# A change to a kernel

A Trainium2 kernel in Tile for eight cores. Each change is traced through the code before it is run; then its result is given, and at the end why.

## The inputs

From the reference program:

~~~python
D_MODEL = 2048
BATCH = 1
SEQ = 512
DEPTH = 1
CHUNK = 64
N_MIXERS = 2
N_RWKV = (DEPTH + N_MIXERS - 1) // N_MIXERS
N_MAMBA = DEPTH // N_MIXERS
RWKV_HEAD = 64
RWKV_HEADS = D_MODEL // RWKV_HEAD
LORA_DECAY = 96
LORA_ICLR = 96
LORA_VALUE = 64
LORA_GATE = 256
GN_EPS = 64e-5
SSM_INNER = 2 * D_MODEL
SSM_HEAD = 64
SSM_HEADS = SSM_INNER // SSM_HEAD
SSM_GROUPS = 8
SSM_HPG = SSM_HEADS // SSM_GROUPS
SSM_STATE = 128
SSM_CONV = 4
SSM_BC = SSM_GROUPS * SSM_STATE
SSM_CONV_DIM = SSM_INNER + 2 * SSM_BC
SSM_PROJ = SSM_INNER + SSM_CONV_DIM + SSM_HEADS
FFN_HIDDEN = 5504
FFN_CONV = 3
RMS_EPS = 1e-6
N_MOD = 6
kernel_name = "rwkv7_mamba2_convffn_sandwich_adaln_trunk"
~~~

The reference program's inputs, by name, type and shape, before any split over the cores:

~~~text
x: bfloat16 [1, 512, 2048]
c: bfloat16 [1, 2048]
ada_w: bfloat16 [2048, 12288]
ada_b: bfloat16 [12288]
ada_table: bfloat16 [1, 12288]
norm_mix_pre: bfloat16 [1, 2048]
norm_mix_post: bfloat16 [1, 2048]
norm_ffn_pre: bfloat16 [1, 2048]
norm_ffn_post: bfloat16 [1, 2048]
rwkv_mu: bfloat16 [1, 6, 2048]
rwkv_w_rkv: bfloat16 [1, 3, 2048, 2048]
rwkv_w0: bfloat16 [1, 2048]
rwkv_w1: bfloat16 [1, 2048, 96]
rwkv_w2: bfloat16 [1, 96, 2048]
rwkv_a0: bfloat16 [1, 2048]
rwkv_a1: bfloat16 [1, 2048, 96]
rwkv_a2: bfloat16 [1, 96, 2048]
rwkv_v0: bfloat16 [0, 2048]
rwkv_v1: bfloat16 [0, 2048, 64]
rwkv_v2: bfloat16 [0, 64, 2048]
rwkv_g1: bfloat16 [1, 2048, 256]
rwkv_g2: bfloat16 [1, 256, 2048]
rwkv_k_k: bfloat16 [1, 2048]
rwkv_k_a: bfloat16 [1, 2048]
rwkv_r_k: bfloat16 [1, 32, 64]
rwkv_ln_w: bfloat16 [1, 2048]
rwkv_ln_b: bfloat16 [1, 2048]
rwkv_w_o: bfloat16 [1, 2048, 2048]
ssm_w_in: bfloat16 [0, 2048, 10304]
ssm_conv_w: bfloat16 [0, 4, 6144]
ssm_conv_b: bfloat16 [0, 6144]
ssm_dt_bias: bfloat16 [0, 64]
ssm_a_log: bfloat16 [0, 64]
ssm_d: bfloat16 [0, 64]
ssm_norm: bfloat16 [0, 4096]
ssm_w_out: bfloat16 [0, 4096, 2048]
ffn_w_in: bfloat16 [1, 2048, 11008]
ffn_conv_w: bfloat16 [1, 3, 11008]
ffn_conv_b: bfloat16 [1, 11008]
ffn_w_out: bfloat16 [1, 5504, 2048]
~~~

## The kernel

This version passes the check below.

~~~python
from contextlib import ExitStack
import ml_dtypes
import numpy as np
import concourse.bass as bass
from concourse import mybir
F = mybir.dt.float32
BF = mybir.dt.bfloat16
A = mybir.AluOpType
ACT = mybir.ActivationFunctionType
GROUPS = [list(range(8))]
ALL = ("core_a", "core_b", "hbm")
D = 2048
T = 512
EXPM05 = 0.6065306597126334
PSUM = bass.MemoryType.PSUM
def input_shard_spec():
    c2 = (None, ALL)
    return {
        "norm_mix_pre": c2,
        "norm_mix_post": c2,
        "norm_ffn_pre": c2,
        "norm_ffn_post": c2,
        "rwkv_w_rkv": (None, None, None, ALL),
        "rwkv_w0": c2,
        "rwkv_w1": (None, None, ALL),
        "rwkv_w2": (None, None, ALL),
        "rwkv_a0": c2,
        "rwkv_a1": (None, None, ALL),
        "rwkv_a2": (None, None, ALL),
        "rwkv_g2": (None, None, ALL),
        "rwkv_k_k": c2,
        "rwkv_k_a": c2,
        "rwkv_r_k": (None, ALL, None),
        "rwkv_ln_w": c2,
        "rwkv_ln_b": c2,
        "rwkv_w_o": (None, ALL, None),
        "ffn_w_out": (None, ALL, None),
    }
def _consts():
    bf = ml_dtypes.bfloat16
    p = np.arange(128)
    ident = np.eye(128, dtype=np.float32)
    same = (p[:, None] // 32) == (p[None, :] // 32)
    strict = (same & (p[None, :] > p[:, None])).astype(np.float32)
    incl = (same & (p[None, :] >= p[:, None])).astype(np.float32)
    bd32 = same.astype(np.float32)
    ones_bd = ((p[:, None] // 64) == (p[None, :] // 64)).astype(np.float32)
    id64 = np.concatenate([np.eye(64), np.eye(64)], 0).astype(np.float32)
    cb = np.concatenate([ident, strict, incl, incl, ones_bd, ones_bd / 64.0, id64, ident - ones_bd / 64.0, strict.T], 1).astype(bf)
    i = p % 32
    j = np.arange(32)
    low = (i[:, None] > j[None, :]).astype(np.float32)
    up = (i[:, None] < j[None, :]).astype(np.float32)
    id32 = (i[:, None] == j[None, :]).astype(np.float32)
    cf = np.concatenate([low, up, id32, bd32, (p[:, None] // 8 == p[None, :] // 8) / float(D)], 1).astype(np.float32)
    sel = (p[None, :] % 8 == np.arange(8)[:, None]).astype(np.float32)
    return cb, cf, sel.astype(bf)
def kernel(tc, ins, outs):
    nc = tc.nc
    V, S, G, PE = nc.vector, nc.scalar, nc.gpsimd, nc.tensor
    out = outs[0]
    rid = nc.sync.partition_id()
    cb_np, cf_np, sel_np = _consts()
    cb_d = nc.inline_tensor(cb_np, name="cst_b")
    cf_d = nc.inline_tensor(cf_np, name="cst_f")
    sel_d = nc.inline_tensor(sel_np, name="cst_s")
    root = ExitStack()
    def pool(name, bufs=1, space=None, stack=root, side="left"):
        if space is None:
            return stack.enter_context(tc.tile_pool(name=name, bufs=bufs, side=side))
        return stack.enter_context(tc.tile_pool(name=name, bufs=bufs, space=space))
    with root:
        cp = pool("cst")
        cb = cp.tile([128, cb_np.shape[1]], BF, name="cb")
        cf = cp.tile([128, cf_np.shape[1]], F, name="cf")
        ident = cb[:, 0:128]
        m_k = cb[:, 128:512]
        ones_bd = cb[:, 512:640]
        mean_bd = cb[:, 640:768]
        id64 = cb[:, 768:832]
        cent_bd = cb[:, 832:960]
        low_bd = cb[:, 960:1088]
        up_bd = cb[:, 128:256]
        low, up, id32 = cf[:, 0:32], cf[:, 32:64], cf[:, 64:96]
        bd32 = cf[:, 96:224]
        pairm = cf[:, 224:352]
        seg = cp.tile([128, T], F, name="seg")
        G.memset(seg[:], 1.0)
        G.memset(seg[:, 0::32], 0.0)
        sel = cp.tile([8, 128], BF, name="sel")
        xr = cp.tile([128, 4, 256], BF, name="xr")
        frow = cp.tile([48, 128], BF, name="frow")
        st2 = cp.tile([128, 32], F, name="st2")
        crow = cp.tile([16, 128], BF, name="crow")
        nc.sync.dma_start(out=crow[:], in_=ins["c"].rearrange("o (k p) -> (o k) p", p=128))
        b20 = cp.tile([128, 3], F, name="b20")
        G.memset(b20[:, 0:1], 6.931471805599453)
        G.memset(b20[:, 1:2], 64e-5)
        G.memset(b20[:, 2:3], 1e-6)
        th = cp.tile([16, 128], F, name="th")
        S.activation(th[:], crow[:], ACT.Tanh, scale=0.5)
        ph = ExitStack()
        px = ExitStack()
        pps = ExitStack()
        pp = pool("prep", stack=pps)
        hp_ = pool("ph", stack=ph)
        xp = pool("px", stack=px, side="right")
        xs = [xp.tile([128, D], BF, name=f"x{tb}") for tb in range(4)]
        csl = xp.tile([16, 128], BF, name="csl")
        adab = xp.tile([1, 2, 256], BF, name="adab")
        adat = xp.tile([1, 2, 256], BF, name="adat")
        nrow = xp.tile([1, 256], BF, name="nrow")
        badd = xp.tile([1, 2, 256], F, name="badd")
        mrow = xp.tile([1, 2, 256], F, name="mrow")
        srow = xp.tile([1, 2, 256], F, name="srow")
        grow = xp.tile([8, 512], F, name="grow")
        st = xp.tile([128, 8], F, name="st")
        ada1 = xp.tile([128, 16, 2, 256], BF, name="ada1")
        ada_v = ins["ada_w"].rearrange("(k p) (j r c) -> r p k j c", p=128, j=6, r=8)
        bt = ins["ada_b"].rearrange("(j r c) -> r j c", j=6, r=8)
        tt_ = ins["ada_table"].rearrange("o (j r c) -> r o j c", j=6, r=8)
        nc.sync.dma_start(out=adab[:], in_=bt[bass.ds(rid, 1), 0:2, :])
        nc.sync.dma_start(out=adat[:], in_=tt_[bass.ds(rid, 1), :, 0:2, :].squeeze(0))
        nc.scalar.dma_start(out=cb[:], in_=cb_d[:])
        for q in range(4):
            for j in range(2):
                nc.sync.dma_start(
                    out=ada1[:, 4 * q : 4 * q + 4, j, :],
                    in_=ada_v[bass.ds(rid, 1), :, 4 * q : 4 * q + 4, j, :].squeeze(0),
                )
        nc.scalar.dma_start(out=nrow[:], in_=ins["norm_mix_pre"][:, :])
        for tb in range(4):
            nc.sync.dma_start(out=xs[tb][:], in_=ins["x"][0, tb * 128 : (tb + 1) * 128, :])
        vrow = cp.tile([128, 128], BF, name="vrow")
        G.memset(vrow[:], 0.0)
        nc.scalar.dma_start(out=vrow[0:96, :], in_=ins["rwkv_mu"].rearrange("o m (k p) -> (o m k) p", p=128))
        nc.scalar.dma_start(out=cf[:], in_=cf_d[:])
        lw = hp_.tile([128, 16, 96], BF, name="lw")
        lwm = hp_.tile([128, 16, 96], BF, name="lwm")
        G.memset(lw[:], 0.0)
        G.memset(lwm[:], 0.0)
        hT = hp_.tile([128, 16, 520], BF, name="hT")
        xx = hp_.tile([128, 16, T], BF, name="xx")
        G.memset(hT[:, :, 0:8], 0.0)
        nc.scalar.dma_start(out=lw[:, :, 0:12], in_=ins["rwkv_w1"][0].rearrange("(k p) n -> p k n", p=128))
        nc.scalar.dma_start(out=lw[:, :, 32:44], in_=ins["rwkv_a1"][0].rearrange("(k p) n -> p k n", p=128))
        g1v = ins["rwkv_g1"][0].rearrange("(k p) (h r i) -> r p k h i", p=128, h=2, r=8)
        for h in range(2):
            nc.sync.dma_start(out=lw[:, :, 64 + 16 * h : 80 + 16 * h], in_=g1v[bass.ds(rid, 1), :, :, h, :].squeeze(0))
        for i, n in enumerate(["rwkv_w0", "rwkv_a0", "rwkv_k_k", "rwkv_k_a", "rwkv_ln_w", "rwkv_ln_b"]):
            nc.scalar.dma_start(out=vrow[96 + 2 * i : 98 + 2 * i, :], in_=ins[n].rearrange("o (k p) -> (o k) p", p=128))
        nc.scalar.dma_start(out=vrow[108:110, :], in_=ins["rwkv_r_k"].rearrange("o (k h) c -> (o k) (h c)", k=2))
        w_rkv = hp_.tile([128, 3, 16, 256], BF, name="w_rkv")
        wv = ins["rwkv_w_rkv"][0].rearrange("j (k p) n -> j p k n", p=128)
        w2 = hp_.tile([96, 256], BF, name="w2")
        a2 = hp_.tile([96, 256], BF, name="a2")
        g2 = hp_.tile([128, 2, 256], BF, name="g2")
        for j in (1, 0, 2):
            for q in range(2):
                nc.sync.dma_start(out=w_rkv[:, j, 8 * q : 8 * q + 8, :], in_=wv[j, :, 8 * q : 8 * q + 8, :])
            if j == 1:
                nc.sync.dma_start(out=w2[:], in_=ins["rwkv_w2"][0])
                nc.sync.dma_start(out=a2[:], in_=ins["rwkv_a2"][0])
                nc.sync.dma_start(out=g2[:], in_=ins["rwkv_g2"][0].rearrange("(h p) n -> p h n", p=128))
        pb = ExitStack()
        ps_l = pool("ps_l", bufs=2, space=PSUM, stack=pb)
        pa = ExitStack()
        ps_a = pool("ps_a", space=PSUM, stack=pa)
        ps_t = pool("ps_t", bufs=2, space=PSUM, stack=pa)
        V.scalar_tensor_tensor(th[:], th[:], 1.0, crow[:], op0=A.add, op1=A.mult)
        V.tensor_scalar(csl[:], th[:], 0.5, None, op0=A.mult)
        pst = ps_a.tile([128, 256], BF, name="pst")
        PE.transpose(pst[:, 0:16], csl[:], ident[0:16, 0:16])
        cT = cp.tile([128, 16], BF, name="cT")
        V.tensor_copy(cT[:], pst[:, 0:16])
        pst2 = ps_a.tile([128, 256], BF, name="pst2")
        vT = cp.tile([128, 128], F, name="vT")
        PE.transpose(pst2[:, 0:96], vrow[0:96, :], ident[0:96, 0:96])
        V.tensor_copy(vT[:, 0:96], pst2[:, 0:96])
        muT = vT[:, 0:96].rearrange("p (m k) -> p m k", m=6)
        for off, m, w in ((0, 3, 12), (32, 4, 12), (64, 5, 32)):
            V.tensor_tensor(lwm[:, :, off : off + w], lw[:, :, off : off + w], muT[:, m, :].unsqueeze(2).broadcast_to([128, 16, w]), op=A.mult)
        g1ps = ps_a.tile([1, 512], F, name="g1ps")
        for k in range(16):
            PE.matmul(g1ps[:], lhsT=cT[:, k : k + 1], rhs=ada1[:, k, :, :].rearrange("p j c -> p (j c)"), start=(k == 0), stop=(k == 15))
        V.tensor_tensor(badd[:], adab[:], adat[:], op=A.add)
        V.tensor_tensor(mrow[:], g1ps[:].rearrange("p (j c) -> p j c", j=2), badd[:], op=A.add)
        V.scalar_tensor_tensor(srow[:, 0, :], mrow[:, 1, :], 1.0, nrow[:], op0=A.add, op1=A.mult)
        V.tensor_copy(srow[:, 1, :], mrow[:, 0, :])
        with tc.collective(replica_groups=GROUPS, shared_outs=[grow[:]], sems=1) as cc:
            inc = cc.remote_dma_broadcast_einops(
                grow[:], srow[:].rearrange("p j c -> p (j c)"), remote_sem=cc.sems[0], repeat="R p f -> S (R p) f")
            cc.wait_inc(cc.sems[0], inc, acquire=[grow[:]])
        for tb in range(4):
            jk = xx[:, 4 * tb : 4 * tb + 4, :].rearrange("p a b -> p (a b)")
            if tb % 2 == 0:
                S.activation(jk, xs[tb][:], ACT.Square, accum_out=st[:, tb : tb + 1])
            else:
                V.scalar_tensor_tensor(jk, xs[tb][:], 1.0, xs[tb][:], op0=A.mult, op1=A.mult, accum_out=st[:, tb : tb + 1])
            S.activation(st[:, 4 + tb : 5 + tb], st[:, tb : tb + 1], ACT.Sqrt, scale=1.0 / D, bias=b20[:, 2:3])
            V.reciprocal(st[:, 4 + tb : 5 + tb], st[:, 4 + tb : 5 + tb])
            V.tensor_scalar(xs[tb][:], xs[tb][:], st[:, 4 + tb : 5 + tb], None, op0=A.mult)
        gps = ps_a.tile([128, 2, 2, 8], F, name="pst")
        for j in range(2):
            for h in range(2):
                o = j * 256 + h * 128
                PE.transpose(gps[:, j, h, :], grow[:, o : o + 128], id32[0:8, 0:8])
        g1T = cp.tile([128, 2, 16], F, name="g1T")
        V.tensor_copy(g1T[:].rearrange("p j (r h) -> p j h r", h=2), gps[:])
        plo = ps_l.tile([96, T], F, name="pl")
        lsd = hp_.tile([96, T], BF, name="lsd")
        def lora1(k):
            PE.matmul(plo[:], lhsT=lw[:, k, :], rhs=hT[:, k, 8:520], start=(k == 0), stop=False)
            PE.matmul(plo[:], lhsT=lwm[:, k, :], rhs=xx[:, k, :], start=False, stop=(k == 15))
        for k in range(16):
            pt = ps_t.tile([128, T], BF, name="pt")
            for tb in range(4):
                PE.transpose(pt[:, tb * 128 : (tb + 1) * 128], xs[tb][:, k * 128 : (k + 1) * 128], ident)
            if k % 4:
                S.activation(hT[:, k, 8:520], pt[:], ACT.Identity, scale=g1T[:, 0, k : k + 1], bias=g1T[:, 1, k : k + 1])
            else:
                V.tensor_scalar(hT[:, k, 8:520], pt[:], g1T[:, 0, k : k + 1], g1T[:, 1, k : k + 1], op0=A.mult, op1=A.add)
            V.tensor_tensor(xx[:, k, :], hT[:, k, 7:519], hT[:, k, 8:520], op=A.subtract)
            if k > 1:
                lora1(k - 2)
        PE.transpose(pst2[:, 128:142], vrow[96:110, :], ident[96:110, 96:110])
        V.tensor_copy(vT[:, 96:110], pst2[:, 128:142])
        w0T, a0T, kkT, kaT, lnw, lnb, rkT = (vT[:, 96 + 2 * i : 98 + 2 * i] for i in range(7))
        hw0 = cp.tile([128, 2], F, name="hw0")
        V.tensor_scalar(hw0[:], w0T, 0.5, None, op0=A.mult)
        ha0 = cp.tile([128, 2], F, name="ha0")
        V.tensor_scalar(ha0[:], a0T, 0.5, None, op0=A.mult)
        omka = cp.tile([128, 2], F, name="omka")
        V.tensor_scalar(omka[:], kaT, -1.0, 1.0, op0=A.mult, op1=A.add)
        nka = cp.tile([128, 2], F, name="nka")
        V.tensor_scalar(nka[:], kaT, -1.0, None, op0=A.mult)
        pa.close()
        lora1(14)
        lora1(15)
        S.activation(lsd[0:12, :], plo[0:12, :], ACT.Tanh)
        V.tensor_copy(lsd[32:44, :], plo[32:44, :])
        S.activation(lsd[64:96, :], plo[64:96, :], ACT.Tanh, scale=0.5)
        V.tensor_scalar(lsd[64:96, :], lsd[64:96, :], 0.5, 0.5, op0=A.mult, op1=A.add)
        lgw = hp_.tile([96, T], BF, name="lgw")
        lga = hp_.tile([96, T], BF, name="lga")
        lgg = hp_.tile([128, 2, T], BF, name="lgg")
        with tc.collective(replica_groups=GROUPS, shared_outs=[lgw[:], lga[:], lgg[:]], sems=3) as cc:
            inc = cc.remote_dma_broadcast_einops(lgw[:], lsd[0:12, :], remote_sem=cc.sems[0], repeat="R i t -> S (R i) t")
            cc.wait_inc(cc.sems[0], inc, acquire=[lgw[:]])
            inc = cc.remote_dma_broadcast_einops(lga[:], lsd[32:44, :], remote_sem=cc.sems[1], repeat="R i t -> S (R i) t")
            cc.wait_inc(cc.sems[1], inc, acquire=[lga[:]])
            inc = cc.remote_dma_broadcast_einops(lgg[:], lsd[64:96, :], remote_sem=cc.sems[2], repeat="R (h i) t -> S (R i) h t", sizes={"h": 2})
            cc.wait_inc(cc.sems[2], inc, acquire=[lgg[:]])
        ld = pp.tile([128, 2, T], F, name="ld", tag="ld")
        aT = pp.tile([128, 2, T], BF, name="aT")
        gT = pp.tile([128, 2, T], BF, name="gT")
        rT = pp.tile([128, 2, T], BF, name="rT")
        kT = pp.tile([128, 2, T], BF, name="kT")
        vvT = pp.tile([128, 2, T], BF, name="vvT")
        mp = pool("mix", bufs=8, stack=ph)
        ps_r = pool("ps_r", bufs=2, space=PSUM, stack=pb)
        def project(j, dst):
            pr_ = [ps_r.tile([128, T], F, name=f"prk{c}") for c in range(2)]
            for k in range(16):
                t1 = mp.tile([128, T], BF, name="t1")
                if k % 2 == 0:
                    V.tensor_scalar(t1[:], xx[:, k, :], muT[:, j, k : k + 1], None, op0=A.mult)
                else:
                    S.activation(t1[:], xx[:, k, :], ACT.Copy, scale=muT[:, j, k : k + 1])
                V.tensor_tensor(t1[:], t1[:], hT[:, k, 8:520], op=A.add)
                for c in range(2):
                    PE.matmul(pr_[c][:], lhsT=w_rkv[:, j, k, c * 128 : (c + 1) * 128], rhs=t1[:], start=(k == 0), stop=(k == 15))
            for c in range(2):
                S.activation(dst[:, c, :], pr_[c][:], ACT.Copy)
        project(1, kT)
        for c in range(2):
            cs_ = slice(c * 128, (c + 1) * 128)
            pz = ps_l.tile([128, T], F, name="pl")
            PE.matmul(pz[:], lhsT=w2[:, cs_], rhs=lgw[:], start=True, stop=True)
            S.activation(ld[:, c, :], pz[:], ACT.Tanh, scale=0.5, bias=hw0[:, c : c + 1])
            pz = ps_l.tile([128, T], F, name="pl")
            PE.matmul(pz[:], lhsT=a2[:, cs_], rhs=lga[:], start=True, stop=True)
            S.activation(aT[:, c, :], pz[:], ACT.Tanh, scale=0.5, bias=ha0[:, c : c + 1])
            pz = ps_l.tile([128, T], F, name="pl")
            PE.matmul(pz[:], lhsT=g2[:, 0, cs_], rhs=lgg[:, 0, :], start=True, stop=False)
            PE.matmul(pz[:], lhsT=g2[:, 1, cs_], rhs=lgg[:, 1, :], start=False, stop=True)
            S.activation(gT[:, c, :], pz[:], ACT.Copy)
        V.tensor_scalar(ld[:], ld[:], 1.0, -0.5 * EXPM05, op0=A.add, op1=A.mult)
        V.tensor_scalar(aT[:], aT[:], -0.5, -0.5, op0=A.mult, op1=A.add)
        project(0, rT)
        project(2, vvT)
        pb.close()
        px.close()
        ph.close()
        late = ExitStack()
        lp = pool("late", stack=late, side="right")
        a2p = pool("ada2", bufs=8, stack=late, side="right")
        adab2 = lp.tile([1, 4, 256], BF, name="adab2")
        adat2 = lp.tile([1, 4, 256], BF, name="adat2")
        nrow2 = lp.tile([1, 3, 256], BF, name="nrow2")
        badd2 = lp.tile([1, 4, 256], F, name="badd2")
        srow2 = lp.tile([1, 4, 256], F, name="srow2")
        nc.sync.dma_start(out=adab2[:], in_=bt[bass.ds(rid, 1), 2:6, :])
        nc.sync.dma_start(out=adat2[:], in_=tt_[bass.ds(rid, 1), :, 2:6, :].squeeze(0))
        for i, n in enumerate(["norm_mix_post", "norm_ffn_pre", "norm_ffn_post"]):
            nc.sync.dma_start(out=nrow2[:, i, :], in_=ins[n][:, :])
        grow2 = cp.tile([8, 1024], F, name="grow2")
        gst = {}
        def late_gemv(i):
            if i > 3:
                return
            hf, kh_ = i // 2, i % 2
            if kh_ == 0:
                gst["ps"] = ps2.tile([1, 512], F, name="g2ps")
            for q in range(4 * kh_, 4 * kh_ + 4):
                at = a2p.tile([128, 2, 2, 256], BF, name="at")
                for j in range(2):
                    nc.sync.dma_start(out=at[:, :, j, :], in_=ada_v[bass.ds(rid, 1), :, 2 * q : 2 * q + 2, 2 + 2 * hf + j, :].squeeze(0))
                for k in range(2):
                    PE.matmul(
                        gst["ps"][:], lhsT=cT[:, 2 * q + k : 2 * q + k + 1], rhs=at[:, k, :, :].rearrange("p j c -> p (j c)"),
                        start=(q == 0 and k == 0), stop=(q == 7 and k == 1))
            if kh_ == 1:
                sl = slice(2 * hf, 2 * hf + 2)
                G.tensor_tensor(badd2[:, sl, :], adab2[:, sl, :], adat2[:, sl, :], op=A.add)
                V.tensor_tensor(badd2[:, sl, :], gst["ps"][:].rearrange("p (j c) -> p j c", j=2), badd2[:, sl, :], op=A.add)
        def late_post():
            G.tensor_tensor(srow2[:, 0, :], badd2[:, 0, :], nrow2[:, 0, :], op=A.mult)
            G.tensor_copy(srow2[:, 1, :], badd2[:, 1, :])
            G.tensor_tensor(srow2[:, 2, :], badd2[:, 2, :], nrow2[:, 1, :], op=A.mult)
            G.tensor_tensor(srow2[:, 2, :], srow2[:, 2, :], nrow2[:, 1, :], op=A.add)
            G.tensor_tensor(srow2[:, 3, :], badd2[:, 3, :], nrow2[:, 2, :], op=A.mult)
            with tc.collective(replica_groups=GROUPS, shared_outs=[grow2[:]], sems=1) as cc:
                inc = cc.remote_dma_broadcast_einops(
                    grow2[:], srow2[:].rearrange("p j c -> p (j c)"), remote_sem=cc.sems[0], repeat="R p f -> S (R p) f")
                cc.wait_inc(cc.sems[0], inc, acquire=[grow2[:]])
        grow2b = cp.tile([8, 1024], BF, name="grow2b")
        gmb = cp.tile([128, 4, 256], BF, name="gmb")
        fT = cp.tile([128, 48], F, name="fT")
        def late_rows(ps):
            V.tensor_copy(grow2b[:], grow2[:])
            for i in range(2):
                po = ps.tile([128, 512], F, name="p3")
                PE.matmul(po[:], lhsT=sel[:], rhs=grow2b[:, 512 * i : 512 * i + 512], start=True, stop=True)
                S.activation(gmb[:, 2 * i : 2 * i + 2, :], po[:].rearrange("p (a c) -> p a c", a=2), ACT.Copy)
            pf_ = ps.tile([128, 48], BF, name="p3")
            PE.transpose(pf_[:], frow[:], ident[0:48, 0:48])
            V.tensor_copy(fT[:], pf_[:])
        scs = ExitStack()
        sp = pool("scan", stack=scs)
        scs1 = ExitStack()
        sp1 = pool("scan1", stack=scs1, side="right")
        pc_ = ExitStack()
        ps1 = pool("ps1", bufs=2, space=PSUM, stack=pc_)
        ps2 = pool("ps2", bufs=1, space=PSUM, stack=pc_)
        psl = pool("psl", bufs=5, space=PSUM, stack=pc_)
        def big(name, dt=BF, p_=None):
            return (p_ or sp1).tile([128, 2, T], dt, name=name)
        arz = sp1.tile([128, 2, 2, 4, 2, 128], BF, name="arz")
        qz = sp.tile([128, 2, 2, T], BF, name="qz", tag="qz")
        mbd = sp.tile([128, 16, 2, 128], BF, name="mbd", tag="mbd")
        for par in range(2):
            o = slice(64 * (1 - par), 64 * (1 - par) + 64)
            G.memset(arz[o, par], 0.0)
        kk0, sq = big("kk0"), big("sq")
        for c in range(2):
            V.tensor_scalar(kk0[:, c, :], kT[:, c, :], kkT[:, c : c + 1], None, op0=A.mult)
        V.tensor_tensor(sq[:], kk0[:], kk0[:], op=A.mult)
        rn = sp1.tile([128, 2, T], F, name="rn")
        rnb = big("rnb")
        for c in range(2):
            pss = ps1.tile([128, T], F, name="p1")
            PE.matmul(pss[:], lhsT=ones_bd, rhs=sq[:, c, :], start=True, stop=True)
            V.tensor_scalar(rn[:, c, :], pss[:], 1e-24, None, op0=A.max)
        S.activation(rn[:], rn[:], ACT.Ln, scale=float(2.0**20))
        S.activation(rnb[:], rn[:], ACT.Exp, scale=-0.5, bias=b20[:, 0:1])
        cs = big("cs", F)
        csx = big("csx", F)
        e1, e2, e3 = big("e1"), big("e2"), big("e3")
        for c in range(2):
            V.tensor_tensor_scan(cs[:, c, :], seg[:], ld[:, c, :], 0.0, op0=A.mult, op1=A.add)
            G.tensor_tensor(csx[:, c, :], cs[:, c, :], ld[:, c, :], op=A.subtract)
            S.activation(e2[:, c, :], cs[:, c, :], ACT.Exp, scale=-1.0)
            S.activation(e3[:, c, :], csx[:, c, :], ACT.Exp)
        kkn = big("kkn")
        ah, bh, kh, rh = big("ah"), big("bh"), big("kh"), big("rh", BF, sp)
        for c in range(2):
            V.tensor_tensor(kkn[:, c, :], kk0[:, c, :], rnb[:, c, :], op=A.mult)
            V.tensor_tensor(bh[:, c, :], kkn[:, c, :], aT[:, c, :], op=A.mult)
            V.tensor_tensor(bh[:, c, :], bh[:, c, :], e2[:, c, :], op=A.mult)
            V.tensor_tensor(ah[:, c, :], kkn[:, c, :], e3[:, c, :], op=A.mult)
            for par in range(2):
                z = slice(64 * par, 64 * par + 64)
                V.tensor_copy(arz[z, par, c, :, 0, :], ah[z, c, :].rearrange("p (t i) -> p t i", i=128))
        pwa = sp.tile([128, 2, 16, 2, 128], BF, name="pwa", tag="pwa")
        pwb = sp.tile([128, 2, 16, 2, 128], BF, name="pwb", tag="pwb")
        pws = [pwa[:, 0], pwa[:, 1], pwb[:, 0], pwb[:, 1], pwa[:, 0]]
        pw0 = pws[0]
        for tb in range(4):
            ts_ = slice(tb * 128, (tb + 1) * 128)
            for f in range(2):
                pn = psl.tile([128, 4, 128], F, name="pn")
                for c in range(2):
                    for par in range(2):
                        a_ = arz[:, par, c, tb, 0, :]
                        b_ = bh[:, c, ts_]
                        PE.matmul(pn[:, 2 * c + par, :], lhsT=b_ if f else a_, rhs=a_ if f else b_, start=True, stop=True)
                V.tensor_tensor(pw0[:, 4 * tb : 4 * tb + 4, f, :], pn[:], (up_bd if f else low_bd).unsqueeze(1).broadcast_to([128, 4, 128]), op=A.mult)
        k2 = big("k2")
        bp, kp = big("bp"), big("kp")
        rk = big("rk", BF, sp)
        pcs = sp1.tile([128, 2, 16], F, name="pcs")
        pcb = sp1.tile([128, 2, 16], BF, name="pcb")
        dp = sp.tile([128, 16, 2, 64], BF, name="dp", tag="dp")
        x0 = sp.tile([128, 4, 2, 2, 128], BF, name="x0", tag="x0")
        wu = sp.tile([128, 4, 2, 2, 128], BF, name="wu", tag="wu")
        lkr = sp.tile([128, 4, 2, 2, 384], BF, name="lkr", tag="lkr")
        tok = {nm: sp.tile([128, 4, 2, 128], BF, name="tk_" + nm) for nm in ("v", "b", "k")}
        def to_tokens(nm, srct):
            pt = ps1.tile([128, 4, 2, 128], BF, name="p1")
            for tb in range(4):
                for c in range(2):
                    PE.transpose(pt[:, tb, c, :], srct[:, c, tb * 128 : (tb + 1) * 128], ident)
            if nm == "a":
                V.tensor_copy(x0[:, :, :, :, 0:64], pt[:].rearrange("p t c (q j) -> p t c q j", q=2))
            else:
                S.activation(tok[nm][:], pt[:], ACT.Copy)
        def scores(tb):
            ts_ = slice(tb * 128, (tb + 1) * 128)
            for c in range(2):
                for par in range(2):
                    pk = ps1.tile([128, 384], F, name="p1")
                    PE.matmul(pk[:, 0:256], lhsT=kh[:, c, ts_], rhs=arz[:, par, c, tb].rearrange("p a i -> p (a i)"), start=True, stop=True)
                    PE.matmul(pk[:, 256:384], lhsT=bh[:, c, ts_], rhs=arz[:, par, c, tb, 1, :], start=True, stop=True)
                    V.tensor_tensor(lkr[:, tb, c, par, :], pk[:], m_k, op=A.mult)
        def lakv(tb):
            pv = ps1.tile([128, 2, 2, 64], F, name="p1")
            for c in range(2):
                for par in range(2):
                    PE.matmul(pv[:, c, par, :], lhsT=lkr[:, tb, c, par, 0:128], rhs=tok["v"][:, tb, c, 64 * par : 64 * par + 64], start=True, stop=True)
            S.activation(x0[:, tb, :, :, 64:128], pv[:], ACT.Copy)
        S.activation(e1[:], cs[:], ACT.Exp)
        S.activation(pcs[:], cs[:, :, 31::32], ACT.Exp)
        V.tensor_copy(pcb[:], pcs[:])
        for c in range(2):
            V.tensor_scalar(k2[:, c, :], aT[:, c, :], nka[:, c : c + 1], omka[:, c : c + 1], op0=A.mult, op1=A.add)
        V.tensor_tensor(k2[:], k2[:], kT[:], op=A.mult)
        V.tensor_tensor(kh[:], k2[:], e2[:], op=A.mult)
        V.tensor_tensor(rh[:], rT[:], e1[:], op=A.mult)
        for par in range(2):
            z = slice(64 * par, 64 * par + 64)
            for c in range(2):
                S.activation(arz[z, par, c, :, 1, :], rh[z, c, :].rearrange("p (t i) -> p t i", i=128), ACT.Copy)
        for c in range(2):
            pcbc = pcb[:, c, :].unsqueeze(2).broadcast_to([128, 16, 32])
            for d_, s_ in ((bp, bh), (kp, kh)):
                G.tensor_tensor(d_[:, c, :].rearrange("p (n i) -> p n i", i=32), s_[:, c, :].rearrange("p (n i) -> p n i", i=32), pcbc, op=A.mult)
        G.tensor_tensor(rk[:], rT[:], k2[:], op=A.mult)
        for par in range(2):
            o = slice(64 * (1 - par), 64 * (1 - par) + 64)
            G.memset(qz[o, par], 0.0)
            G.memset(mbd[o, :, :, 64 * par : 64 * par + 64], 0.0)
        for c in range(2):
            G.tensor_tensor(
                dp[:, :, c, :], pcb[:, c, :].unsqueeze(2).broadcast_to([128, 16, 64]),
                id64.unsqueeze(1).broadcast_to([128, 16, 64]), op=A.mult)
        def extra(step, tb):
            n = 4 * step + tb
            if n == 0:
                to_tokens("v", vvT)
            elif n == 1:
                to_tokens("a", ah)
            elif 2 <= n < 6:
                scores(n - 2)
                lakv(n - 2)
            elif n == 8:
                to_tokens("b", bp)
            elif n == 9:
                to_tokens("k", kp)
            if n >= 6 and n % 3 == 0:
                late_gemv((n - 6) // 3)
        nev = [0]
        def evac(dst, src):
            nev[0] += 1
            if nev[0] % 5 in (0, 2, 4):
                S.activation(dst, src, ACT.Copy)
            else:
                V.tensor_copy(dst, src)
        def square(step, tb):
            cur = pws[step]
            nx = pws[step + 1]
            for f in range(2):
                pn = psl.tile([128, 4, 128], F, name="pn")
                for h in range(4):
                    g = 4 * tb + h
                    PE.matmul(pn[:, h, :], lhsT=cur[:, g, 1 - f, :], rhs=cur[:, g, f, :], start=True, stop=True)
                evac(nx[:, 4 * tb : 4 * tb + 4, f, :], pn[:])
        def apply(step, tb):
            src, dst = (x0, wu) if step % 2 == 0 else (wu, x0)
            px_ = psl.tile([128, 4, 128], F, name="pn")
            xs_ = src[:, tb].rearrange("p c q x -> p (c q x)")
            PE.matmul(px_[:].rearrange("p h x -> p (h x)"), lhsT=ident, rhs=xs_, start=True, stop=False, skip_group_check=True)
            for h in range(4):
                PE.matmul(px_[:, h, :], lhsT=pws[step][:, 4 * tb + h, 1, :], rhs=src[:, tb, h // 2, h % 2, :], start=False, stop=(h == 3), skip_group_check=True)
            evac(dst[:, tb].rearrange("p c q x -> p (c q) x"), px_[:])
        for step in range(4):
            for tb in range(4):
                square(step, tb)
                extra(step, tb)
                if step > 1:
                    apply(step - 2, tb)
        for step in range(2, 5):
            for tb in range(4):
                apply(step, tb)
        late_post()
        scs1.close()
        late.close()
        pc_.close()
        wip = pool("w_in", side="right")
        w_o = wip.tile([128, 2, D], BF, name="w_o")
        w_out = wip.tile([128, 6, D], BF, name="w_out")
        w_in = wip.tile([128, 16, 1392], BF, name="w_in")
        G.memset(w_in[:, :, 1328:1344], 0.0)
        wiv = ins["ffn_w_in"][0].rearrange("(k p) (s r c) -> r p k s c", p=128, s=2, r=8)
        nc.sync.dma_start(out=w_o[:], in_=ins["rwkv_w_o"][0].rearrange("(k p) n -> p k n", p=128))
        nc.sync.dma_start(out=sel[:], in_=sel_d[:])
        xrv = ins["x"].rearrange("o (b r q) (h c) -> r o b (q h) c", b=4, r=8, h=8)
        for b in range(4):
            nc.sync.dma_start(out=xr[:, b, :], in_=xrv[bass.ds(rid, 1), 0, b].squeeze(0))
        G.memset(frow[:], 0.0)
        cw = ins["ffn_conv_w"].rearrange("o t (s r c) -> r o t s c", s=2, r=8)
        cbv = ins["ffn_conv_b"].rearrange("o (s r c) -> r o s c", s=2, r=8)
        for s in range(2):
            for t in range(4):
                src = (cw[bass.ds(rid, 1), 0, t, s, :] if t < 3 else cbv[bass.ds(rid, 1), 0, s, :])
                r0 = (s * 4 + t) * 6
                nc.sync.dma_start(out=frow[r0 : r0 + 5, :], in_=src[:, 0:640].rearrange("o (k p) -> (o k) p", p=128))
                nc.sync.dma_start(out=frow[r0 + 5 : r0 + 6, 0:48], in_=src[:, 640:688])
        for q in range(2):
            ks = slice(8 * q, 8 * q + 8)
            for s in range(2):
                src = wiv[bass.ds(rid, 1), :, ks, s, :].squeeze(0)
                nc.sync.dma_start(out=w_in[:, ks, 640 * s : 640 * s + 640], in_=src[:, :, 0:640])
                nc.sync.dma_start(out=w_in[:, ks, 1280 + 64 * s : 1328 + 64 * s], in_=src[:, :, 640:688])
        nc.sync.dma_start(out=w_out[:, 0:5, :], in_=ins["ffn_w_out"][0, 0:640, :].rearrange("(k p) n -> p k n", p=128))
        nc.sync.dma_start(out=w_out[0:48, 5, :], in_=ins["ffn_w_out"][0, 640:688, :])
        pg = ExitStack()
        psy = pool("psy", bufs=1, space=PSUM, stack=pg)
        pss_ = pool("pss", bufs=1, space=PSUM, stack=pg)
        ps4 = pool("ps4", bufs=1, space=PSUM, stack=pg)
        pf = ExitStack()
        psm = pool("psm", bufs=1, space=PSUM, stack=pf)
        pMN = psm.tile([128, 4, 2, 2, 2, 64], F, name="pMN")
        nt = sp.tile([128, 4, 4, 2, 64], BF, name="nt", tag="nt")
        def chunk_maps(tb):
            v = tb % 2
            for cc_ in range(4):
                for par in range(2):
                    z = slice(64 * par, 64 * par + 64)
                    PE.matmul(pMN[z, cc_, v, 0], lhsT=ident[z, z], rhs=dp[z, 4 * tb + cc_, :, :], start=True, stop=False, skip_group_check=True)
            for c in range(2):
                for op in range(3):
                    for par in range(2):
                        for cc_ in range(4):
                            rs = slice(32 * cc_, 32 * cc_ + 32)
                            z = slice(64 * par, 64 * par + 64)
                            Bt = tok["b"][rs, tb, c, 64 * par : 64 * par + 64]
                            Kt = tok["k"][rs, tb, c, 64 * par : 64 * par + 64]
                            Vt = tok["v"][rs, tb, c, 64 * par : 64 * par + 64]
                            if op == 0:
                                PE.matmul(pMN[z, cc_, v, 0, c], lhsT=wu[rs, tb, c, par, 0:64], rhs=Bt, start=False, stop=False, skip_group_check=True)
                            elif op == 1:
                                PE.matmul(pMN[z, cc_, v, 1, c], lhsT=Bt, rhs=wu[rs, tb, c, par, 64:128], start=False, stop=False, skip_group_check=True)
                            else:
                                PE.matmul(pMN[z, cc_, v, 1, c], lhsT=Kt, rhs=Vt, start=False, stop=(c == 1), skip_group_check=True)
            for par in range(2):
                z = slice(64 * par, 64 * par + 64)
                dst = mbd[z, 4 * tb : 4 * tb + 4, :, 64 * par : 64 * par + 64]
                if par:
                    S.activation(dst, pMN[z, :, v, 0], ACT.Copy)
                else:
                    V.tensor_copy(dst, pMN[z, :, v, 0])
            S.activation(nt[:, tb], pMN[:, :, v, 1], ACT.Copy)
        yps = [psy.tile([128, T], F, name=f"y{c}") for c in range(2)]
        sal = sp.tile([128, 16, 2, 64], BF, name="sal", tag="dp")
        def y_local(c, tb):
            ts_ = slice(tb * 128, (tb + 1) * 128)
            for par in range(2):
                z = slice(64 * par, 64 * par + 64)
                PE.matmul(yps[c][z, ts_], lhsT=wu[:, tb, c, par, 64:128], rhs=lkr[:, tb, c, par, 256:384], start=(tb == 0), stop=False, skip_group_check=True)
                PE.matmul(yps[c][z, ts_], lhsT=tok["v"][:, tb, c, 64 * par : 64 * par + 64], rhs=lkr[:, tb, c, par, 128:256], start=False, stop=False, skip_group_check=True)
        def q_map(c):
            pq = ps4.tile([128, T], F, name="p3")
            for par in range(2):
                z = slice(64 * par, 64 * par + 64)
                PE.matmul(pq[z, :], lhsT=ident[z, z], rhs=rh[z, c, :], start=True, stop=False, skip_group_check=True)
            for tb in range(4):
                ts_ = slice(tb * 128, (tb + 1) * 128)
                for par in range(2):
                    z = slice(64 * par, 64 * par + 64)
                    PE.matmul(pq[z, ts_], lhsT=wu[:, tb, c, par, 0:64], rhs=lkr[:, tb, c, par, 256:384], start=False, stop=(tb == 3), skip_group_check=True)
            for par in range(2):
                z = slice(64 * par, 64 * par + 64)
                S.activation(qz[z, par, c, :], pq[z, :], ACT.Copy)
        def bonus(c):
            pm = ps4.tile([128, T], F, name="p3")
            PE.matmul(pm[:], lhsT=ones_bd, rhs=rk[:, c, :], start=True, stop=True)
            V.tensor_tensor(rk[:, c, :], pm[:], vvT[:, c, :], op=A.mult)
            V.tensor_scalar(rk[:, c, :], rk[:, c, :], lnb[:, c : c + 1], None, op0=A.add)
            V.tensor_tensor(rk[:, c, :], rk[:, c, :], gT[:, c, :], op=A.mult)
            V.tensor_scalar(gT[:, c, :], gT[:, c, :], lnw[:, c : c + 1], None, op0=A.mult)
        def y_state(ci):
            us = slice(ci * 32, ci * 32 + 32)
            for c in range(2):
                for par in range(2):
                    PE.matmul(yps[c][64 * par : 64 * par + 64, us], lhsT=sal[:, ci, c, :], rhs=qz[:, par, c, us], start=False, stop=(ci == 15), skip_group_check=True)
        for c in range(2):
            V.tensor_scalar(rk[:, c, :], rk[:, c, :], rkT[:, c : c + 1], None, op0=A.mult)
        chunk_maps(0)
        chunk_maps(1)
        for ci in range(16):
            tb, cc_ = ci // 4, ci % 4
            if ci == 0:
                V.tensor_copy(sal[:, 1], nt[:, 0, 0])
            elif ci < 15:
                pS = pss_.tile([128, 2, 64], F, name="pS")
                for c in range(2):
                    PE.matmul(pS[:, c, :], lhsT=mbd[:, ci, c, :], rhs=sal[:, ci, c, :], start=True, stop=True)
                V.tensor_tensor(sal[:, ci + 1], pS[:], nt[:, tb, cc_], op=A.add)
            if ci in (2, 4):
                chunk_maps(2 if ci == 2 else 3)
            if ci in (3, 5):
                q_map((ci - 3) // 2)
            if 6 <= ci < 14:
                y_local((ci - 6) // 4, (ci - 6) % 4)
            if ci in (7, 9):
                bonus((ci - 7) // 2)
            if ci == 11:
                late_rows(ps4)
                S.activation(st2[:, 31:32], gmb[:, 3, 255:256], ACT.Ln, scale=0.0, bias=b20[:, 1:2])
            if ci >= 14:
                for k in range(7 * (ci - 14) + 1, 7 * (ci - 14) + 8):
                    y_state(k)
        y_state(15)
        pf.close()
        ps5 = pool("ps5", bufs=4, space=PSUM, stack=pg)
        yb = big("yb", BF, sp)
        yc2 = sp.tile([128, 2, T], BF, name="yc2", tag="x0")
        rs_ = sp.tile([128, 2, T], F, name="rs_", tag="wu")
        ybf = big("ybf", BF, sp)
        for c in range(2):
            S.activation(yb[:, c, :], yps[c][:], ACT.Copy)
        pms = []
        for c in range(2):
            pm = ps5.tile([128, T], F, name="p5")
            PE.matmul(pm[:], lhsT=cent_bd, rhs=yb[:, c, :], start=True, stop=True)
            S.activation(yc2[:, c, :], pm[:], ACT.Square)
            V.tensor_copy(ybf[:, c, :], pm[:])
        for c in range(2):
            pm = ps5.tile([128, T], F, name="p5")
            PE.matmul(pm[:], lhsT=mean_bd, rhs=yc2[:, c, :], start=True, stop=True)
            S.activation(rs_[:, c, :], pm[:], ACT.Ln, bias=b20[:, 1:2])
        rsb = sp.tile([128, 2, T], BF, name="rsb", tag="dp")
        for c in range(2):
            S.activation(rsb[:, c, :], rs_[:, c, :], ACT.Exp, scale=-0.5)
            V.tensor_tensor(gT[:, c, :], gT[:, c, :], rsb[:, c, :], op=A.mult)
            V.tensor_tensor(yb[:, c, :], ybf[:, c, :], gT[:, c, :], op=A.mult)
            V.tensor_tensor(yb[:, c, :], yb[:, c, :], rk[:, c, :], op=A.add)
        S.activation(st2[:, 31:32], rsb[:, 1, 511:512], ACT.Sqrt, scale=0.0, bias=b20[:, 1:2])
        pg.close()
        part = sp.tile([128, 4, D], BF, name="part", tag="pwb")
        rc = sp.tile([128, 4, 8, 256], BF, name="rc", tag="pwa")
        pho = ExitStack()
        pso = pool("pso", bufs=4, space=PSUM, stack=pho)
        psq = pool("psq", bufs=1, space=PSUM, stack=pho)
        uu = sp.tile([128, 4, 256], F, name="uu", tag="wu")
        junk2 = cp.tile([128, 256], BF, name="junk2")
        x1 = sp.tile([128, 4, 256], F, name="x1", tag="qz")
        xn2 = sp.tile([128, 4, 256], BF, name="xn2", tag="x0")
        h2s = sp.tile([128, 4, 16, 16], BF, name="h2s", tag="nt")
        h2a = sp.tile([128, 4, 8, 16, 16], BF, name="h2a", tag="lkr")
        def piece(t, tb):
            return t[:, 128 * tb : 128 * tb + 128]
        def rstd(dst, src, pr):
            PE.matmul(pr, lhsT=pairm, rhs=src, start=True, stop=True)
            S.activation(dst, pr, ACT.Sqrt, bias=b20[:, 2:3])
            V.reciprocal(dst, dst)
        prs = psq.tile([128, 8], F, name="prs")
        def acc_rows(tb):
            pacc = psq.tile([128, 256], F, name=f"pacc{tb % 2}")
            for r in range(8):
                PE.matmul(pacc[:], lhsT=ident, rhs=rc[:, tb, r, :], start=(r == 0), stop=(r == 7))
            S.activation(junk2[:], pacc[:], ACT.Square, accum_out=st2[:, tb : tb + 1])
            V.tensor_tensor(uu[:, tb, :], pacc[:], gmb[:, 0, :], op=A.mult)
        def pair_stat(p, n):
            o = 8 * n + 2 * p
            rstd(st2[:, o + 4 : o + 6], st2[:, o : o + 2], prs[:, 4 * n + 2 * p : 4 * n + 2 * p + 2])
        def pair_res(p):
            for tb in (2 * p, 2 * p + 1):
                V.scalar_tensor_tensor(x1[:, tb, :], uu[:, tb, :], st2[:, 4 + tb : 5 + tb], xr[:, tb, :], op0=A.mult, op1=A.add)
                S.activation(junk2[:], x1[:, tb, :], ACT.Square, accum_out=st2[:, 8 + tb : 9 + tb])
            for tb in (2 * p, 2 * p + 1):
                V.tensor_tensor(uu[:, tb, :], x1[:, tb, :], gmb[:, 2, :], op=A.mult)
        def pair_h2(p):
            for tb in (2 * p, 2 * p + 1):
                V.scalar_tensor_tensor(xn2[:, tb, :], uu[:, tb, :], st2[:, 12 + tb : 13 + tb], gmb[:, 1, :], op0=A.mult, op1=A.add)
            for tb in (2 * p, 2 * p + 1):
                ph2 = psq.tile([128, 2, 128], BF, name=f"ph2{tb % 2}", tag=f"pacc{tb % 2}")
                for g in range(2):
                    PE.transpose(ph2[:, g, :], xn2[:, tb, 128 * g : 128 * g + 128], ident)
                dst = h2s[:, tb].rearrange("p (h g) q -> p g h q", g=2)
                src = ph2[:].rearrange("p g (q h) -> p g h q", h=8)
                if tb % 2:
                    S.activation(dst, src, ACT.Copy)
                else:
                    V.tensor_copy(dst, src)
        with tc.collective(replica_groups=GROUPS, shared_outs=[rc[:], h2a[:]], sems=8) as cc:
            def project_o(tb):
                for n in range(4):
                    po = pso.tile([128, 512], F, name="po")
                    for c in range(2):
                        PE.matmul(po[:], lhsT=piece(yb[:, c, :], tb), rhs=w_o[:, c, n * 512 : (n + 1) * 512], start=(c == 0), stop=(c == 1))
                    if n % 2:
                        S.activation(part[:, tb, n * 512 : (n + 1) * 512], po[:], ACT.Copy)
                    else:
                        V.tensor_copy(part[:, tb, n * 512 : (n + 1) * 512], po[:])
                inc = cc.remote_dma_broadcast_einops(
                    rc[:, tb], part[:, tb, :], remote_sem=cc.sems[tb],
                    rearrange="R (S p) (h c) -> S (p h) R c", sizes={"h": 8, "S": 8})
                cc.wait_inc(cc.sems[tb], inc, acquire=[rc[:, tb]])
            def send_h2(f):
                inc = cc.remote_dma_broadcast_einops(
                    h2a[:, f].rearrange("p r k t -> p r (k t)"), h2s[:, f].rearrange("p k t -> p (k t)"), remote_sem=cc.sems[4 + f], repeat="R p f -> S p R f")
                cc.wait_inc(cc.sems[4 + f], inc, acquire=[h2a[:, f]])
            with tc.manual_schedule():
                project_o(0)
                project_o(1)
                project_o(2)
                acc_rows(0)
                project_o(3)
                acc_rows(1)
                pair_stat(0, 0)
                pair_res(0)
                acc_rows(2)
                pair_stat(0, 1)
                acc_rows(3)
                pair_h2(0)
                pair_stat(1, 0)
                pair_res(1)
                send_h2(0)
                send_h2(1)
                pair_stat(1, 1)
                pair_h2(1)
                send_h2(2)
                send_h2(3)
        pho.close()
        ffs = ExitStack()
        fp = pool("ffn", bufs=2, stack=ffs)
        cvs = [pp.tile([128, 2, T], F, name="cv0", tag="ld"), sp.tile([128, 2, T], F, name="cv1", tag="x0")]
        tgs = sp.tile([128, 2, T], F, name="tg", tag="dp")
        pfi = ExitStack()
        psu = pool("psu", bufs=3, space=PSUM, stack=pfi)
        psv = pool("psv", bufs=4, space=PSUM, stack=pfi)
        psp = pool("psp", space=PSUM, stack=pfi)
        hid = sp.tile([128, 6, T], BF, name="hid", tag="mbd")
        def conv(ps, n, s, j):
            u = fp.tile([128, 528], BF, name=f"u{s}")
            G.memset(u[0:n, 0:16], 0.0)
            S.activation(u[0:n, 16:528], ps, ACT.Copy)
            o = cvs[s][:, j % 2]
            w = [fT[0:n, (s * 4 + t) * 6 + j : (s * 4 + t) * 6 + j + 1] for t in range(4)]
            V.tensor_scalar(o[0:n, :], u[0:n, 16:528], w[2], w[3], op0=A.mult, op1=A.add)
            V.scalar_tensor_tensor(o[0:n, :], u[0:n, 15:527], w[1], o[0:n, :], op0=A.mult, op1=A.add)
            V.scalar_tensor_tensor(o[0:n, :], u[0:n, 14:526], w[0], o[0:n, :], op0=A.mult, op1=A.add)
            return o
        for j in (0, 5, 1, 2, 3, 4):
            n = 128 if j < 5 else 48
            if j < 5:
                cols = [(128 * j, 128), (640 + 128 * j, 128)]
            else:
                cols = [(1280, 112)]
            pus = [psu.tile([128, T], F, name="pu") for _ in cols]
            for f in range(2) if j == 0 else (None,):
                for pu, (o, m) in zip(pus, cols):
                    for k in range(16):
                        dst, rhs = pu[0:m, :], h2a[:, :, :, k, :]
                        if f is not None:
                            dst, rhs = pu[0:m, 256 * f : 256 * f + 256], h2a[:, 2 * f : 2 * f + 2, :, k, :]
                        PE.matmul(
                            dst.rearrange("p (b r q) -> p b r q", r=8, q=16), lhsT=w_in[:, k, o : o + m], rhs=rhs,
                            start=(k == 0), stop=(k == 15), skip_group_check=True)
            gsrc = pus[0][0:n, :]
            vsrc = pus[1][0:n, :] if j < 5 else pus[0][64:112, :]
            cg = conv(gsrc, n, 0, j)
            cv = conv(vsrc, n, 1, j)
            tg = tgs[:, j % 2]
            S.activation(tg[0:n, :], cg[0:n, :], ACT.Tanh, scale=0.5)
            V.scalar_tensor_tensor(tg[0:n, :], tg[0:n, :], 1.0, cg[0:n, :], op0=A.add, op1=A.mult)
            V.scalar_tensor_tensor(hid[0:n, j, :], tg[0:n, :], 0.5, cv[0:n, :], op0=A.mult, op1=A.mult)
        fr = [fp.tile([128, 256], BF, name=f"fr{i}", bufs=1) for i in range(4)]
        fin = sp.tile([128, 4, 8, 256], BF, name="fin", tag="pwa")
        xo_ = sp.tile([128, 4, 256], BF, name="xo", tag="nt")
        xo = [xo_[:, i] for i in range(4)]
        pr4 = psp.tile([128, 4], F, name="pr4")
        ov = out.rearrange("o (b r q) (h c) -> o b (q h) r c", b=4, r=8, h=8)
        def ffn_out(tb, mid=None):
            pvs = [psv.tile([128, 512], F, name="pv") for _ in range(4)]
            def mm(j, nq):
                n = 128 if j < 5 else 48
                PE.matmul(pvs[nq][:], lhsT=piece(hid[0:n, j, :], tb), rhs=w_out[0:n, j, nq * 512 : (nq + 1) * 512], start=(j == 0), stop=(j == 4))
            def evac_part(nq):
                if nq % 2:
                    S.activation(part[:, tb, nq * 512 : (nq + 1) * 512], pvs[nq][:], ACT.Copy)
                else:
                    V.tensor_copy(part[:, tb, nq * 512 : (nq + 1) * 512], pvs[nq][:])
            order = (0, 5, 1, 2, 3, 4)
            if tb == 0:
                for j in order:
                    for nq in range(4):
                        mm(j, nq)
            for nq in range(4):
                if tb > 0:
                    for j in order:
                        mm(j, nq)
                if nq == 0 and mid is not None:
                    rows_b(mid)
                evac_part(nq)
        def send(sc, gs):
            outs_ = [fr[t][:] for t in sc] + [fin[:, t] for t in gs]
            with tc.collective(replica_groups=GROUPS, shared_outs=outs_, shared_ins=[part[:, t, :] for t in sc], sems=len(outs_)) as cc:
                inc = {}
                for i, t in enumerate(sc):
                    inc[i] = cc.remote_dma_broadcast_einops(
                        fr[t][:], part[:, t, :], remote_sem=cc.sems[i],
                        reduce="R (S p) (h c) -> S (p h) c", sizes={"h": 8, "S": 8}, op=A.add)
                for i, t in enumerate(gs):
                    i += len(sc)
                    inc[i] = cc.remote_dma_broadcast_einops(fin[:, t], xo[t], remote_sem=cc.sems[i], repeat="R p f -> S p R f")
                for i, t in enumerate(sc):
                    cc.wait_inc(cc.sems[i], inc[i], acquire=[fr[t][:]], acquire_for_writing=[part[:, t, :]])
                for i, t in enumerate(gs):
                    i += len(sc)
                    cc.wait_inc(cc.sems[i], inc[i], acquire=[fin[:, t]])
            for t in gs:
                nc.sync.dma_start(out=ov[0, t], in_=fin[:, t])
        def rows_a(tb):
            S.activation(junk2[:], fr[tb][:], ACT.Square, accum_out=st2[:, 16 + tb : 17 + tb])
            V.tensor_tensor(uu[:, tb, :], fr[tb][:], gmb[:, 3, :], op=A.mult)
        def rows_b(tb):
            rstd(st2[:, 20 + tb : 21 + tb], st2[:, 16 + tb : 17 + tb], pr4[:, tb : tb + 1])
            V.scalar_tensor_tensor(xo[tb], uu[:, tb, :], st2[:, 20 + tb : 21 + tb], x1[:, tb, :], op0=A.mult, op1=A.add)
        with tc.manual_schedule(engines={mybir.EngineType.PE, mybir.EngineType.Activation, mybir.EngineType.DVE}):
            ffn_out(0)
            S.activation(st2[:, 31:32], hid[:, 4, 0:1], ACT.Sqrt, scale=0.0, bias=b20[:, 1:2])
            send([0], [])
            ffn_out(1)
            rows_a(0)
            send([1], [])
            ffn_out(2, 0)
            rows_a(1)
            send([2], [0])
            ffn_out(3, 1)
            rows_a(2)
            rows_b(2)
            send([3], [1, 2])
            rows_a(3)
            rows_b(3)
            send([], [3])
        pfi.close()
        ffs.close()
        scs.close()
        pps.close()
~~~

## The check

Each version is built for the chip and then run in the instruction-level simulator with its race detector on. The run must end, and the outputs must be finite and agree with the reference within bounds. A version can fail by a data race, a semaphore race, a deadlock, NaN or inf, wrong values, a read of memory that it has not written, or a refusal by the build. The simulator fills memory that was never written with NaN and refuses most reads of bytes that still belong to an earlier tile. Tile gives a tile its slot at its first write; tiles of one tag take their slots in the order in which the code first writes them, while other ready work may be reordered; a deadlock over slots is found when the kernel is built. The race detector takes semaphore waits and drains, with what follows from them, as order. Queue order serves between TensorE's matmuls and transposes, except in the row-tile case below; on another engine it does not order a compute instruction's write after an earlier compute instruction's read, whatever the distance. It also counts as data races, when nothing orders them, two engines on one PSUM bank and 32-partition quadrant, reads included; two matmuls from different row tiles of one tiling mode into one bank and quadrant; and two Pool instructions in which different Q7 cores both read or both write the same 16 partitions, the cores being counted from each operand's start partition. A wait on an engine's compute instruction covers its earlier compute instructions. Most reads of SBUF or PSUM bytes last written under another tensor's name are refused, padding included.

## Change 1, to the kernel above

~~~diff
--- before.py
+++ after.py
@@ -803,7 +803,7 @@
         xo = [xo_[:, i] for i in range(4)]
         pr4 = psp.tile([128, 4], F, name="pr4")
         ov = out.rearrange("o (b r q) (h c) -> o b (q h) r c", b=4, r=8, h=8)
-        def ffn_out(tb, mid=None):
+        def ffn_out(tb, mid=None, then=None):
             pvs = [psv.tile([128, 512], F, name="pv") for _ in range(4)]
             def mm(j, nq):
                 n = 128 if j < 5 else 48
@@ -824,6 +824,7 @@
                         mm(j, nq)
                 if nq == 0 and mid is not None:
                     rows_b(mid)
+                    then()
                 evac_part(nq)
         def send(sc, gs):
             outs_ = [fr[t][:] for t in sc] + [fin[:, t] for t in gs]
@@ -855,14 +856,12 @@
             send([0], [])
             ffn_out(1)
             rows_a(0)
-            send([1], [])
-            ffn_out(2, 0)
+            ffn_out(2, 0, lambda: send([1], [0]))
             rows_a(1)
-            send([2], [0])
-            ffn_out(3, 1)
+            ffn_out(3, 1, lambda: send([2], [1]))
             rows_a(2)
             rows_b(2)
-            send([3], [1, 2])
+            send([3], [2])
             rows_a(3)
             rows_b(3)
             send([], [3])
~~~

### Trace

1. Hunks in order.
   - `def ffn_out(tb, mid=None, then=None)` adds a callable parameter and touches no memory.
   - `then()` is inserted after `rows_b(mid)` at `nq == 0`, ahead of the four `evac_part` calls that write `part[:, tb]`.
   - The driver drops `send([1], [])`, `send([2], [0])` and `send([3], [1, 2])`. It uses `send([1], [0])` inside `ffn_out(2)`, `send([2], [1])` inside `ffn_out(3)`, and `send([3], [2])` after `rows_b(2)`. Buffers: `part` (tag pwb), `fr0..3`, `fin` (pwa), `xo` (nt), collective semaphores.

2. Python names. `then()` sits under `nq == 0 and mid is not None`. The calls with `mid` 0 and 1 both pass a lambda; `ffn_out(0)` and `ffn_out(1)` leave `mid` None, so `None()` is never called. `mid=0` passes because the test is `is not None`. `send` is defined before the driver runs, and the lambdas hold literals, so no loop variable is captured late.

3. Coverage. Scatter lists are now [0],[1],[2],[3],[]; gather lists are [],[0],[1],[2],[3]. Each `fr[t]` is filled once and each `ov[0, t]` stored once. Semaphores per collective (`sems=len(outs_)`) go from 1,1,2,3,1 to 1,2,2,2,1, eight in all both times. In `send([1], [0])`, i=0 is the reduce and i=0+1=1 the gather; `inc[0]` and `inc[1]` meet `cc.sems[0]` and `cc.sems[1]`, so no two transfers share one semaphore.

4. Is the reduce source complete when sent? `part[:, 1, :]` is written by the four `evac_part` calls of `ffn_out(1)`, each 512 columns, 2048 together, before `ffn_out(2)` is entered. `part[:, 2, :]` is completed by the end of `ffn_out(2)`, ahead of `send([2], [1])` in `ffn_out(3)`. `part[:, 3, :]` is complete before `send([3], [2])`. The tempting mistake would be sending the block being evacuated, but the indices are one behind `tb`.

5. Do the evacuations after `then()` collide with the transfer? In `ffn_out(2)` they write `part[:, 2, ...]`, byte range 8192 to 12287 of each partition's row, while the collective shares `part[:, 1, :]`, bytes 4096 to 8191. In `ffn_out(3)` the pair is blocks 3 and 2. The ranges are disjoint.

6. Is the gather source ready? `rows_b(0)` writes `xo[0]` with `V.scalar_tensor_tensor(xo[tb], ...)` directly before `send([1], [0])`. It needs `st2[:, 16:17]` and `uu[:, 0]`, written by `rows_a(0)` before `ffn_out(2)`. For the middle trip, `rows_a(1)` precedes `ffn_out(3, 1, ...)`, whose `rows_b(1)` writes `xo[1]`. Then `rows_b(2)` precedes `send([3], [2])`, and `rows_b(3)` precedes `send([], [3])`. No `xo` slice is rewritten, so no write can overtake a DMA read.

7. Could waiting form a cycle? `send([1], [0])` now needs `rows_b(0)`, hence `fr[0]`, which comes from `send([0], [])`. That depends only on `ffn_out(0)`. `rows_a(1)` needs `fr[1]` from the second collective, and comes after it in the code. `rows_b(1)` needs that, and the third collective needs `rows_b(1)`. `rows_a(2)` waits for the third, `rows_a(3)` for the fourth. Every arrow points back, and all eight cores trace the same sequence.

8. Slots under the fixed PE, ACT and DVE order. `ffn_out(2)` allocates four `pv` tiles; bufs is 4. Its PE order is the matmuls of nq 0, the `rstd` matmul, then nq 1 to 3. Each new `pv` waits for an evacuation in `ffn_out(1)`, already earlier on its engine. The `evac_part(0)` behind `rows_b(0)` does not feed `rows_b(0)`: `pr4` is a separate tile. Banks are 3+4+1 = 8, unchanged.

9. First writes. `fin` takes tag pwa after `rc`, whose last reader is `acc_rows(3)`, before the FFN. Its first write moves from the third collective to the second, still after that. `xo_` follows `h2s` in tag nt, and `rows_b(0)` keeps its place as first writer.

10. Does the earlier output DMA read settled data? `nc.sync.dma_start(out=ov[0, t], in_=fin[:, t])` follows the `wait_inc` with `acquire=[fin[:, t]]`. Other blocks of `fin` being written later are disjoint. The internals of `tc.collective` are not printed; the mixed form of one reduce and one gather already occurs as `send([2], [0])`.

11. Weighing. No arithmetic changes, and no dependence points forward. The riskiest new access is the reduce reading `part[:, 1, :]` while `evac_part` fills `part`; the index `part[:, tb, ...]` with tb=2 closes it. A pass is expected, the residual doubt being the unseen collective lowering in the middle of a fixed schedule.

Verdict before the run: it passes the check (chance of passing: 88 in 100).

### Result

The version passed the check.

## Why change 1 passed

A near version read memory that it had not written, or went out of bounds:

~~~text
concourse.bass_interp.WorkerFailure: Worker process crashed during simulation: 5 (exit code 1), 8 (exit code 1)
Worker 5 raised RuntimeError: Attempt to read data for sbuf tensor xo_2508 (id: 200) accessed memory that's potentially conflicting with
- h2s_2000 (line 680, id: 177)
(The other workers' errors are in this exception's `raised`, and on stderr.)
~~~

From that version to this one:

~~~diff
--- before.py
+++ after.py
@@ -804,5 +804,5 @@
         pr4 = psp.tile([128, 4], F, name="pr4")
         ov = out.rearrange("o (b r q) (h c) -> o b (q h) r c", b=4, r=8, h=8)
-        def ffn_out(tb, mid=None):
+        def ffn_out(tb, mid=None, then=None):
             pvs = [psv.tile([128, 512], F, name="pv") for _ in range(4)]
             def mm(j, nq):
@@ -825,4 +825,5 @@
                 if nq == 0 and mid is not None:
                     rows_b(mid)
+                    then()
                 evac_part(nq)
         def send(sc, gs):
@@ -856,9 +857,7 @@
             ffn_out(1)
             rows_a(0)
-            send([1], [0])
-            ffn_out(2, 0)
+            ffn_out(2, 0, lambda: send([1], [0]))
             rows_a(1)
-            send([2], [1])
-            ffn_out(3, 1)
+            ffn_out(3, 1, lambda: send([2], [1]))
             rows_a(2)
             rows_b(2)
~~~

The place most easily broken is the gather of `xo[t]`. `send` pushes it with `cc.remote_dma_broadcast_einops(fin[:, t], xo[t], ...)`, and its only writer is `V.scalar_tensor_tensor(xo[tb], ...)` in `rows_b`. Tile derives dependencies from the order in which the code issues accesses, so the writer must be issued before the send.

In this version `then()` stands directly after `rows_b(mid)`. So `send([1], [0])` follows `rows_b(0)`, and `send([2], [1])` follows `rows_b(1)`. The index is right as well: `mid` is 0 and 1, the gathered blocks.

The near version issued `send([1], [0])` before `ffn_out(2, 0)`, which contains `rows_b(0)`. `xo_` shares tag `nt` with `h2s` and had not yet been written, so the push read bytes still owned by the earlier tile. The message names that pair: `xo_2508` against `h2s_2000`. By the same order its `send([2], [1])` stood ahead of `rows_b(1)`, the writer of `xo[1]`; the message names the two tiles and not the block, and that second fault was not reported separately.

The deciding rule, that most reads of bytes still belonging to an earlier tile are refused, the push of `xo[t]` among them, comes from the stated check and the message; the order of the sends comes from the code.

The early send does not stall the evacuations behind it: `wait_inc` executes nothing by default, this core's later uses of the acquired buffers wait (for `part`, under `acquire_for_writing=`, later writes only), and the evacuations behind it touch none of those blocks.

On a chip. No chip run of this version is shown, and a pass in the simulator leaves that open.

The trace in hindsight. Step 11 errs only in calling the reduce of `part[:, 1, :]` beside the evacuations new, since the code before the change already issued `send([1], [])` ahead of `ffn_out(2, 0)`. Step 6 decided it: `rows_b(0)` writes `xo[0]` directly before `send([1], [0])`, and likewise for blocks 1, 2 and 3. Step 9 supplied the other half, that `xo_` follows `h2s` in tag `nt` with `rows_b(0)` as first writer. Step 11 ranked the `part` reduce as riskiest, though the near version failed on `xo`; step 6 had already closed that access. Recounted: semaphores 1+2+2+2+1 = 8 and banks 3+4+1 = 8. Step 10 left the collective's internals open; the pass settles that doubt for the simulator only.

To carry over. When a change moves a send earlier or merges sends, find for each block it pushes the line that writes that block and check that it is issued before the send, above all where the tile reuses a slot by tag.
